# A change to a kernel

A Trainium2 kernel in raw Bass. Each change is traced through the code before it is run; then its result is given, and at the end why.

## The inputs

From the reference program:

~~~python
D_MODEL = 1024
BATCH = 1
SEQ = 256
DEPTH = 2
RET_HEADS = 4
RET_DK = 128
RET_DV = 128
FOX_HEADS = 8
FOX_DH = 64
D_FF = 2816
CHUNK = 128
Q_BLOCK = 128
ROPE_BASE = 10000.0
EPS = 1e-6
RET_QK = RET_HEADS * RET_DK
RET_V = RET_HEADS * RET_DV
FOX_W = FOX_HEADS * FOX_DH
IN_SPLITS = (RET_QK, RET_QK, RET_V, RET_V, FOX_W, FOX_W, FOX_W, FOX_HEADS, D_MODEL, D_MODEL)
IN_COLS = sum(IN_SPLITS)
GRID_W = 64
CTX_LEN = 256
HEAD_DIM = 64
A_Q_HEADS = 16
A_KV_HEADS = 4
A_GROUP = A_Q_HEADS // A_KV_HEADS
WINDOW = 128
BLOCK = 128
B_HEADS = D_MODEL // (2 * HEAD_DIM)
N_EXPERTS = 16
N_GROUPS = 4
GROUP_SIZE = N_EXPERTS // N_GROUPS
TOP_K = 2
GROUP_SCORE_K = 2
D_EXPERT = D_MODEL // 2
ROPE_THETA = 10000.0
N_A_LAYERS = (DEPTH + 1) // 2
N_B_LAYERS = DEPTH // 2
DEEPNORM_ALPHA = (2 * DEPTH) ** 0.25
DEEPNORM_BETA = (8 * DEPTH) ** -0.25
LN_EPS = 1e-6
SUBLN_EPS = 1e-5
NEG_INF = -1e30
ATTN_SCALE = HEAD_DIM ** -0.5
F32 = jnp.float32
_drawn_inputs = setup_inputs
def setup_inputs(seed=0):
    out = dict(first_inputs(seed))
    for name, value in second_inputs(seed + 1).items():
        if name != "x":
            out[name + "_2"] = value
    return out
def setup_inputs(seed=0):
    import zlib
    import numpy as np
    out = dict(_drawn_inputs(seed))
    spreads = {}
    factors = {'norm_ffn1': 3.225,
     'ret_norm': 16.758,
     'norm_ffn2': 3.668,
     'b_ada_2': 3.131,
     'sink_a_2': 56.348,
     'lambda_b_2': 6.026,
     'subln_b_2': 124.097,
     'b_forget': 3.361,
     'norm_final': 3.169}
    for name, (base, spread) in spreads.items():
        noise = np.random.default_rng([zlib.crc32(name.encode()), seed]).standard_normal(out[name].shape)
        drawn = base * np.exp(spread * noise) if base else spread * noise
        out[name] = __import__('jax').numpy.asarray(drawn.astype(out[name].dtype))
    for name, factor in factors.items():
        out[name] = (out[name] * factor).astype(out[name].dtype)
    return out
~~~

## The kernel

This version passes the check below. Parts that the changes do not touch are left out, as marked.

~~~python
from contextlib import ExitStack
import numpy as np
import concourse.bass as bass
from concourse import mybir
P = 128
D = 1024
FF = 2816
NE = 16
DE = 512
ALU = mybir.AluOpType
ACT = mybir.ActivationFunctionType
F32 = mybir.dt.float32
F32R = mybir.dt.float32r
U32 = mybir.dt.uint32
AX = mybir.AxisListType.X
# ... lines 16 to 37 left out
    tok = (np.arange(2)[None, :] * P + i[:, None]).astype(np.float32)
# ... lines 39 to 59 left out
    def up(self, event=None, by=1):
        self.n += by
        if event is not None:
            self.also(event)
        return self.handle, by
    def also(self, event):
        assert event not in self.seen, event
        self.seen[event] = self.n
    def at(self, event):
        return self.handle, (1 if self.known is None else self.known[event])
    def last(self):
        return self.handle, self.n
# ... lines 72 to 74 left out
    def wait_ge(self, handle, value):
        if self.met.get(id(handle), 0) < value:
            self.met[id(handle)] = value
            self.e.wait_ge(handle, value)
class Banks:
    def __init__(self, ids):
        self.ids, self.i = ids, 0
    def take(self):
        self.i += 1
        return self.ids[(self.i - 1) % len(self.ids)]
NRAW = 4
SUB = 1024
NSPLIT = 5
AHEAD = NSPLIT - 1
BLOCKS = [(512 * j, 512) for j in range(5)] + [(2560, 256)]
# ... lines 90 to 94 left out
def build(nc, A, out, consts, decay, known):
    with ExitStack() as ctx:
# ... lines 97 to 105 left out
        FR = sb("FR", [P, 8192], F32R)
# ... lines 107 to 109 left out
        HB = sb("HB", [P, 2, D])
        GB = sb("GB", [P, 2, D])
        SC = sb("SC", [P, 13700])
# ... lines 113 to 117 left out
        MK = sb("MK", [P, 384], F32R)
        PS = [ctx.enter_context(nc.psum_tensor(f"PS{i}", [P, 512], F32)) for i in range(8)]
# ... lines 120 to 127 left out
        bias_in, hid_in, fold_in, g1_in, g2_in = ([count(f"{n}{i}") for i in range(2)] for n in (
            "mod_bias_landed", "hidden_rows_landed", "fold_rows_landed", "attention_gate_landed", "expert_gate_landed"))
        x_in, mod_out, gain_in, hd_out, yd_out, yd_end, xg_in, yf_in, yg_in = ([count(f"{n}{i}") for i in range(2)] for n in (
            "x_landed", "mod_stored", "gain_landed", "hd_stored", "yd_stored", "yd_last_stored", "xg_landed",
            "first_results_landed", "second_results_landed"))
        more_pe, more_act, more_dve, more_gate, more_up, more_down, more_xg, more_yd = (count(f"more_{n}") for n in (
            "pe_done", "act_done", "dve_done", "gate_landed", "up_landed", "down_landed", "xg_landed", "yd_stored"))
        C, at = {}, 0
# ... lines 136 to 146 left out
        sink, subln, rbias, lamb, crow = small(16), small(128), small(16), small(256), small(128)
        stat = small(512)
        ccol, csig = small(16), small(16)
        lt, l2, neglam, negsink = small(128), small(2), small(1), small(16)
# ... lines 151 to 156 left out
        X4h = FR[:, 0:4096].rearrange("p (k t) -> p k t", k=8)
        X4l = FR[:, 4096:8192].rearrange("p (k t) -> p k t", k=8)
        rs = [stat[:, t:t + 1] for t in range(2)]
        VX = SC[:, 10240:12288]
        def carve(*widths, at=0, limit=13700):
            pieces = []
            for w in widths:
                pieces.append(SC[:, at:at + w])
                at += w
            assert at <= limit, (at, limit)
            return pieces
        def heads(t, n):
            return t.rearrange("p (h d) -> p h d", h=n)
        def tile(x, t):
            return x[:, :, t * P:(t + 1) * P]
        def half_of(t, v):
            return t[:, 512 * v:512 * v + 512]
        bank = {}
        freed = [[] for _ in range(8)]
        chunks, parts, of = [], [], {}
# ... lines 177 to 179 left out
        def plan(name, w, k0, nk, c0, ncol, gain, whole=False):
            n, ks, mine = len(chunks), max(1, SUB // ncol), []
            chunks.append((w, k0, nk, c0, ncol, gain))
            for k in range(0, nk, ks):
                mine.append(len(parts))
                if whole:
                    whole_parts.add(len(parts))
                else:
                    splits.append(len(parts))
                parts.append((n, k, min(ks, nk - k)))
            span.append((mine[0], mine[-1]))
            of.setdefault(name, []).extend(mine)
            return mine
# ... lines 193 to 233 left out
        def hi_parts(e, q, m, most=NSPLIT):
            for _ in range(min(most, until(m) - split_hi[0])):
                i = split_hi[0]
                j = splits[i]
                split_hi[0] += 1
                n = parts[j][0]
                q.wait_ge(raw_in[n % NRAW].handle, 16 * (n // NRAW + 1))
                if i >= NSPLIT:
                    q.wait_ge(*pe.at(f"used {splits[i - NSPLIT]}"))
                for c, g in chunk_cuts(j):
                    e.activation(HI[:, i % NSPLIT, c], raw_of(j)[:, c], ACT.Copy,
                                 scale=1.0 if g is None else g).then_inc(*hi_done.up())
                hi_done.also(j)
        def lo_parts(e, q, m, most=NSPLIT):
            for _ in range(min(most, until_low(m) - split_lo[0])):
                i = split_lo[0]
                j = splits[i]
                split_lo[0] += 1
                q.wait_ge(*hi_done.at(j))
                for c, g in chunk_cuts(j):
                    hi = HI[:, i % NSPLIT, c].bitcast(F32)
                    if g is None:
                        e.tensor_tensor(LO[:, i % NSPLIT, c], raw_of(j)[:, c], hi, ALU.subtract).then_inc(*lo_done.up())
                    else:
                        e.scalar_tensor_tensor(LO[:, i % NSPLIT, c], raw_of(j)[:, c], g, hi, ALU.mult,
                                               ALU.subtract).then_inc(*lo_done.up())
                lo_done.also(j)
        def load_chunks(e, q, m, end=None):
# ... lines 262 to 288 left out
        def pe_free(q, b):
            for c, event in freed[b]:
                q.wait_ge(*c.at(event))
        def pe_gemm(e, q, name, w, k0, nk, c0, ncol, xh, xl, tiles, banks, first, last, gain=None):
# ... lines 293 to 312 left out
        def pe_proj(e, q, name, w, c0, ncol, xh, xl, tiles, banks, gain=None):
            if ncol > 256:
                pe_gemm(e, q, name, w, 0, 4, c0, ncol, xh[:, 0:4, :], xl[:, 0:4, :], tiles, banks, True, False, gain)
                pe_gemm(e, q, name, w, 4, 4, c0, ncol, xh[:, 4:8, :], xl[:, 4:8, :], tiles, banks, False, True, gain)
# ... lines 317 to 323 stand in the diff
                for m in mine:
                    n, k, kk = parts[m]
# ... lines 326 to 340 left out
        def pe_turn(e, q, name, srcs, rot):
            b = pe_bank(q, name, rot)
            pe_free(q, b)
            for k, s in enumerate(srcs):
                x = e.matmul(PS[b][:, k * P:k * P + P], s, ident, start=True, stop=True, is_transpose=True)
            x.then_inc(*pe.up(name))
            return b
        def blocks(src, n=4, at=0):
            return [src[:, (at + k) * P:(at + k + 1) * P] for k in range(n)]
        def every(src, n, at=0):
            x = src.rearrange("p (q k) -> p k q", k=n)
            return [x[:, at + k, :] for k in range(4)]
        def turned(name, m=4):
            return PS[bank[name]][:, 0:m * P].rearrange("p (k c) -> p k c", k=m)
        def act_hi(e, q, name, dst, m=4):
            q.wait_ge(*pe.at(name))
            e.activation(dst, turned(name, m), ACT.Copy).then_inc(*act.up(f"{name} hi"))
        def dve_lo(e, q, name, dst, hi, m=4):
            q.wait_ge(*act.at(f"{name} hi"))
            e.tensor_tensor(dst, turned(name, m), hi.bitcast(F32), ALU.subtract).then_inc(*dve.up(f"{name} lo"))
# ... lines 361 to 433 left out
                e.tensor_tensor(rs[t], rs[t], C["half"].to_broadcast([P, 1]), ALU.pow).then_inc(
                    *pool.up(f"{s} rs {t}"))
# ... lines 436 to 619 left out
        side = {(0, 0): 0, (0, 1): 1, (0, 2): 0, (1, 0): 0, (1, 1): 0, (1, 2): 1}
# ... lines 621 to 658 left out
        def dve_ada(e, q, s, groups, stage):
            for l, g in groups:
                v = side[l, g]
                for k in range(8):
                    if s not in SPLIT_FROM:
                        lo_parts(e, q, of[f"ada {l}{g}{k}"][0])
                    yield
                q.wait_ge(*pe.at(f"ada {l}{g}"))
                q.wait_ge(*bias_in[v].at(f"bias {l}{g}"))
                e.tensor_tensor(stage[v], PS[5][:, :], stage[v], ALU.add).then_inc(*dve.up(f"mod {l}{g}"))
        def sp_ada(e, q, s, groups):
            for l, g in groups:
                for k in range(8):
# ... lines 672 to 678 stand in the diff
# ... lines 679 to 1165 left out
                e.tensor_tensor(ss, ss, C["half"].to_broadcast([P, 4]), ALU.pow).then_inc(*pool.up(f"{s} ret rs {t}"))
# ... lines 1167 to 1184 left out
        def act_row(e, q, landed, event, l, which, sec, dst):
            q.wait_ge(*mod_out[side[l, sec // 2]].at(f"mod {l}{sec // 2}"))
            e.dma_start(dst, spread_rows(MOD[l, which:which + 1, 1024 * sec:1024 * sec + 1024])).then_inc(
                *landed.up(event, by=16))
# ... lines 1189 to 1220 left out
        def dve_last_x(e, q):
# ... lines 1222 to 1228 left out
            e.reduce_sum(l2, lt2, AX).then_inc(*dve.up("lambda sums"))
        def dve_small(e, q):
            q.wait_ge(*act.at("lambda exp"))
# ... lines 1232 to 1238 stand in the diff
            for t in range(2):
                q.wait_ge(*dve.at(f"last ms {t}"))
                e.tensor_tensor(rs[t], rs[t], C["half"].to_broadcast([P, 1]), ALU.pow).then_inc(
# ... lines 1242 to 1269 left out
        def act_fold_rows(e, q, s, l, secs, which, G, B):
            act_row(e, q, fold_in[which], None, l, which, secs[0], G)
            act_row(e, q, fold_in[which], f"{s} fold rows {which}", l, which, secs[1], B)
# ... lines 1273 to 1306 left out
            e.tensor_tensor(mv(g, 1), mv(g, 1), C["half"].to_broadcast([P, 1]), ALU.pow).then_inc(
                *pool.up(f"{s} rstd {g}"))
# ... lines 1309 to 1319 left out
        def dve_rope(e, q, src, nh, t, ta, tb, event):
# ... lines 1321 to 1326 left out
            for half in range(2):
# ... lines 1328 to 1352 stand in the diff
            q.wait_ge(*dve.at(f"{s} {ready}"))
            for h in range(2):
                b = pe_turn(e, q, f"{s} oT {t}{h}", blocks(HBS[t % 2], 4, 4 * h), rot)
# ... lines 1356 to 1362 stand in the diff
                    pe_hidden_T(e, q, s, (2, 3), HBS, rot2)
                q.wait_ge(*dve.at(f"{s} hT {g}1 lo"))
# ... lines 1365 to 1371 stand in the diff
                bb = [pe_bank(q, f"{s} p{blk} {t}", rot) for t in range(4)]
# ... lines 1373 to 1380 left out
                if last is not None:
# ... lines 1382 to 1401 stand in the diff
                        else:
                            e.matmul(B[:, 0:256], qq, kk[:, 256:512], start=True, stop=True).then_inc(
                                *pe.up(f"{s} qk {u}"))
# ... lines 1405 to 1438 stand in the diff
            act_hidden_T(e, q, s, (0, 1, 2, 3))
            def turn_in(blk):
# ... lines 1441 to 1447 stand in the diff
                for m in of[f"{s} p{blk}"]:
# ... lines 1449 to 1451 left out
                for t in range(4):
                    src = PS[bank[f"{s} p{blk} {t}"]][:, :]
                    q.wait_ge(*pe.at(f"{s} p{blk} {t}"))
                    if t >= 2:
# ... lines 1456 to 1466 stand in the diff
                        e.activation(a_v[:, 256 * t:256 * t + 256], src[:, 256:512], ACT.Copy).then_inc(
                            *act.up(f"{s} v {t}"))
                if blk == A_BLOCKS[1]:
                    q.wait_ge(*dve.at("lambda sums"))
# ... lines 1471 to 1510 stand in the diff
            lo_parts(e, q, of[f"{s} p2"][0])
# ... lines 1512 to 1514 left out
            for blk in A_BLOCKS:
                for m in of[f"{s} p{blk}"]:
                    lo_parts(e, q, m)
                for t in range(2):
# ... lines 1519 to 1523 left out
                    before = f"{s} tok {blk}{t}"
# ... lines 1525 to 1599 stand in the diff
        O_TILES = [(0, 1, 2, 3), (0, 1)]
        O_FROM = ["qa", "qb"]
# ... lines 1602 to 1609 stand in the diff
            for h in range(2):
# ... lines 1611 to 1613 left out
                    freed[bb[i]] = [(dve, f"{s} gated {t}{h}")]
# ... lines 1615 to 1621 stand in the diff
                act_fold_rows(e, q, s, l, (4, 3), w, *o_fold[w])
            hi_parts(e, q, of[f"{s} p0"][0])
# ... lines 1624 to 1690 left out
        x_g, x_y, x_fold = [x_g0, x_g1], [x_y0, x_y1], [(x_f0, x_f2), (SC[:, 10628:11652], SC[:, 11652:12676])]
        x_fold_t = SC[:, 12676:13700]
# ... lines 1693 to 1766 left out
        def further(e, q, l, mine, one, first=None, end=None, i=0):
# ... lines 1768 to 1782 left out
                        e.inc_swdge_sem([c.handle], [c.n - n], mode="add")
# ... lines 1784 to 1897 left out
        def pe_down(e, q, name, w, xh, xl, banks):
            for k0 in (0, 2):
                for m in plan(name, w, k0, 2, 0, D, None):
# ... lines 1901 to 1903 left out
                    for h in range(2):
                        if k == 0:
                            pe_free(q, banks[h])
                        o, hh, ll = PS[banks[h]][:, :], half_of(hi[:, 0, :], h), half_of(lo[:, 0, :], h)
# ... lines 1908 to 1912 left out
# ... lines 1913 to 1919 stand in the diff
            m, = plan(f"{s} router", ("w_router_2",), 0, 8, 0, 16, None)
# ... lines 1921 to 1999 left out
        def act_moe(e, q, l):
# ... lines 2001 to 2017 left out
            e.activation(x_z[0][:, 0:16 * NT], PS[bank[f"{s} scores"]][:, 0:16 * NT], ACT.Exp, scale=-1.0).then_inc(
                *act.up(f"{s} exp"))
            for t in range(NT):
# ... lines 2021 to 2028 stand in the diff
# ... lines 2029 to 2035 left out
            for i in range(NE + 1):
# ... lines 2037 to 2042 stand in the diff
                    act_hi(e, q, f"{s} pT {i - 1}", x_pT[(i - 1) % 2][0])
# ... lines 2044 to 2073 left out
            if l == 0:
# ... lines 2075 to 2080 stand in the diff
            q.wait_ge(*dve.at(f"{s} weights"))
            e.activation(ya, ya, ACT.Copy, scale=x_s2[:, 12 + t:13 + t]).then_inc(*act.up(f"{s} first {t}"))
# ... lines 2083 to 2208 left out
        def dve_moe(e, q, l):
# ... lines 2210 to 2220 left out
            if l == 1:
# ... lines 2222 to 2224 left out
                q.wait_ge(*gain_in[1].at("g o1"))
            dve_list(e, q, l)
            for _ in dve_ada(e, q, s, X_FILL[l], x_stage):
                pass
# ... lines 2229 to 2235 stand in the diff
                    dve_lo(e, q, f"{s} pT {i - 1}", x_pT[(i - 1) % 2][1], x_pT[(i - 1) % 2][0])
# ... lines 2237 to 2337 left out
        b_k4 = b_k.rearrange("p (n t) -> p n t", n=8)
# ... lines 2339 to 2349 stand in the diff
                    b = pe_turn(e, q, f"{s} tT {blk}{t}", blocks(b_tok[t]), rot2)
                    freed[b] = [(act, f"{s} tT in {blk}{t}")]
            for blk in range(6):
                tiles = b_tiles(blk)
# ... lines 2354 to 2361 left out
                    pe_by_tile(e, q, f"{s} p{blk}", ("wqkv_b_2", 0), 512 * blk, X4h, X4l, tiles, bb, ready)
                else:
                    pe_proj(e, q, f"{s} p{blk}", ("wqkv_b_2", 0), 512 * blk, 512, X4h, X4l, tiles, bb)
                for t in tiles:
                    if blk >= 4:
# ... lines 2367 to 2375 stand in the diff
            n = 16
            for i in range(n + 6):
                if i < n:
                    t, h = i // 8, i % 8
                    for m in range(2):
                        b = pe_bank(q, f"{s} qk {i}{m}", rot3)
                        pe_free(q, b)
# ... lines 2383 to 2388 stand in the diff
                    b = pe_turn(e, q, f"{s} pT {u}", blocks(b_p[u % 3]), rot3)
# ... lines 2390 to 2402 left out
                if i - 6 == 7:
                    pe_out_T(e, q, s, 0, "normed 0", rot3)
# ... lines 2405 to 2411 stand in the diff
            def turn_in(blk):
                for t in b_tiles(blk):
                    dst = (b_q4 if blk < 2 else b_k4)[:, 4 * (blk % 2):4 * (blk % 2) + 4, t * P:t * P + P]
                    q.wait_ge(*pe.at(f"{s} tT {blk}{t}"))
                    if blk == 0:
                        q.wait_ge(*pe.at(f"{s} hT 11"))
                    e.activation(dst, turned(f"{s} tT {blk}{t}"), ACT.Copy, scale=0.125 if blk < 2 else 1.0).then_inc(
                        *act.up(f"{s} tT in {blk}{t}"))
# ... lines 2420 to 2425 stand in the diff
                    turn_in(blk - 1)
                for t in b_tiles(blk):
                    src = PS[bank[f"{s} p{blk} {t}"]][:, :]
# ... lines 2429 to 2438 left out
            for i in range(n + 6):
                if i < n:
                    for m in range(2):
                        c = 2 * i + m
                        q.wait_ge(*dve.at(f"{s} nm {i}{m}"))
                        q.wait_ge(*pe.at(f"{s} pT {i - 3}" if i > 2 else f"{s} tT 31"))
# ... lines 2445 to 2450 stand in the diff
                    q.wait_ge(*pe.at(f"{s} pv {u - 2}" if u > 1 else f"{s} tT 33"))
                    e.activation(b_pt[u % 2].rearrange("p (k c) -> p k c", k=4), turned(f"{s} pT {u}"),
                                 ACT.Copy).then_inc(*act.up(f"{s} pT in {u}"))
                if i - 6 == 7:
# ... lines 2455 to 2460 stand in the diff
            q.wait_ge(*dve.last())
            e.scalar_tensor_tensor(b_hid[t], stream(t), mv(t, 0), G, ALU.subtract, ALU.mult).then_inc(*dve.up())
            q.wait_ge(*dve.last())
            e.scalar_tensor_tensor(b_hid[t], b_hid[t], mv(t, 1), B, ALU.mult, ALU.add).then_inc(*dve.up(f"qb hid {t}"))
        def dve_attn_b(e, q):
            s = "qb"
            before = None
            for blk in range(6):
                if blk == 2:
# ... lines 2470 to 2475 stand in the diff
                    if (blk, i) in ((0, 2), (1, 3)):
# ... lines 2477 to 2487 left out
            for i in range(n + 6):
# ... lines 2489 to 2493 left out
                if 0 <= i - 1 < n:
                    u = i - 1
                    s0, s1, ra = b_ss[:, 2 * u:2 * u + 1], b_ss[:, 2 * u + 1:2 * u + 2], b_ra[:, u:u + 1]
                    p0, p1 = (half_of(b_p[u % 3], m) for m in range(2))
                    q.wait_ge(*act.at(f"{s} exp {u}1"))
                    e.reciprocal(s1, s1).then_inc(*dve.up())
                    q.wait_ge(*dve.last())
# ... lines 2501 to 2506 stand in the diff
# ... lines 2507 to 2534 left out
        def pool_attn_b(e, q):
# ... lines 2536 to 2545 left out
            for t in range(2):
                for hh in range(2):
                    ss = stat[:, 480 + 8 * t + 4 * hh:484 + 8 * t + 4 * hh]
                    q.wait_ge(*dve.at(f"{s} ms {t}{hh}"))
# ... lines 2550 to 2566 stand in the diff
# ... lines 2567 to 2661 left out
    _, known = program(None)
    nc, _ = program(known)
    r = _run(nc, [arrays], core_ids=[0])
    return r.results[0]["out_0"]
~~~

## The check

Each version is built for the chip and then run in the instruction-level simulator with its race detector on. The run must end, and the outputs must be finite and agree with the reference within bounds. A version can fail by a data race, a semaphore race, a deadlock, NaN or inf, wrong values, a read of memory that it has not written, or a refusal by the build. The simulator fills memory that was never written with NaN and refuses most reads of bytes that still belong to an earlier tile. The race detector takes semaphore waits and drains, with what follows from them, as order. Queue order serves between TensorE's matmuls and transposes, except in the row-tile case below; on another engine it does not order a compute instruction's write after an earlier compute instruction's read, whatever the distance. It also counts as data races, when nothing orders them, two engines on one PSUM bank and 32-partition quadrant, reads included; two matmuls from different row tiles of one tiling mode into one bank and quadrant; and two Pool instructions in which different Q7 cores both read or both write the same 16 partitions, the cores being counted from each operand's start partition. A wait on an engine's compute instruction covers its earlier compute instructions. Most reads of SBUF or PSUM bytes last written under another tensor's name are refused, padding included.

## Change 1, to the kernel above

~~~diff
--- before.py
+++ after.py
@@ -317,7 +317,7 @@
             else:
                 pe_gemm(e, q, name, w, 0, 8, c0, ncol, xh, xl, tiles, banks, True, True, gain)
         def pe_by_tile(e, q, name, w, c0, xh, xl, tiles, banks, ready, gain=None):
-            mine = [m for k0 in (0, 4) for m in plan(name, w, k0, 4, c0, 512, gain)]
+            mine = of.get(name) or [m for k0 in (0, 4) for m in plan(name, w, k0, 4, c0, 512, gain)]
             for i, t in enumerate(tiles):
                 ready(t)
                 pe_free(q, banks[i])
@@ -672,7 +672,7 @@
                     for m in of[f"ada {l}{g}{k}"]:
                         load_chunks(e, q, m)
         M_FILL = [[(0, 0), (0, 1)], [(0, 2)]]
-        SPLIT_FROM = {"mix0": 7, "mix1": 4, "qa": 32}
+        SPLIT_FROM = {"mix0": 7, "mix1": 4, "qa": 30, "qb": 0}
         def fills(i):
             return 2 if i < 2 else 1
         def copies(i):
@@ -1232,7 +1232,6 @@
             e.tensor_tensor(neglam, l2[:, 1:2], l2[:, 0:1], ALU.subtract).then_inc(*dve.up())
             q.wait_ge(*dve.last())
             e.tensor_scalar(neglam, neglam, -LAM_INIT, None, ALU.add).then_inc(*dve.up())
-            e.memset(a_stage[0], 0.0).then_inc(*dve.up())
             e.tensor_scalar(negsink, sink, -1.0, None, ALU.mult).then_inc(*dve.up())
             e.tensor_scalar(subln, subln, 1.0 - LAM_INIT, None, ALU.mult).then_inc(*dve.up("small"))
         def pool_last_norm(e, q):
@@ -1328,25 +1327,19 @@
                 e.tensor_tensor(b5[:, :, :, half, :], src5[:, :, :, 1 - half, :],
                                 s4[:, :, half, :].unsqueeze(1).to_broadcast([P, nh, 2, 16]), ALU.mult).then_inc(
                                     *dve.up(event if half else None))
-        def paired(x):
-            return x.rearrange("p (g v d) -> p v g d", g=4, v=2)
-        def grouped(x):
-            return x.rearrange("p (v g d) -> p v g d", v=2, g=4)
-        a_q, a_k, a_v, a_tok0, a_tok1, a_p0, a_p1, a_p2, a_pt0, a_pt1, a_st = carve(
-            4096, 1024, 1024, 512, 512, 512, 512, 512, 512, 512, 900, limit=10628)
-        a_p, a_pt, a_tok = [a_p0, a_p1, a_p2], [a_pt0, a_pt1], [a_tok0, a_tok1, a_pt0, a_pt1]
-        a_stage = [a_st[:, 0:512], a_tok0]
+        a_q, a_k, a_v, a_tok0, a_tok1, a_p0, a_p1, a_p2, a_p3 = carve(4096, 2048, 1024, *[512] * 6, limit=10628)
+        a_hb = [half_of(HB[:, b, :], v) for b in range(2) for v in range(2)]
+        a_p, a_pt = [a_p2, a_p3, *a_hb[2:], *a_hb[:2], a_p0, a_p1], [a_tok0, a_tok1]
+        a_tok = [a_tok0, a_tok1, *a_hb[:2]]
         a_q4 = a_q.rearrange("p (n t) -> p n t", n=8)
-        a_k4 = a_k.rearrange("p (n t) -> p n t", n=2)
+        a_k4 = a_k.rearrange("p (n t) -> p n t", n=4)
         a_nm, a_ss, a_sk = stat[:, 64:128], stat[:, 128:192], stat[:, 192:256]
         HBS = [HB[:, 0, :], HB[:, 1, :]]
         A_BLOCKS = (2, 0, 1)
-        A_FILL = [(1, 0), (1, 2)]
-        def a_head(u):
-            j = u % 16
-            return 4 * (2 * (j // 8) + j % 2) + j // 2 % 4
-        def a_column(u):
-            return 16 * (u // 16) + a_head(u)
+        def twice(x):
+            return x.rearrange("p (n d) -> p n d", n=4).unsqueeze(2).to_broadcast([P, 4, 2, 64])
+        def doubled(x):
+            return x.rearrange("p (n v d) -> p n v d", n=4, v=2)
         def a_keys(t):
             return range(4) if t < 2 else range(2, 4)
         def pe_out_T(e, q, s, t, ready, rot):
@@ -1356,7 +1349,7 @@
                 freed[b] = [(dve, f"{s} oT {t}{h} lo")]
         def pe_attn_a(e, q):
             s = "qa"
-            rot, rot2, fill = Banks([0, 1, 2, 3]), Banks([4, 5, 6, 7]), pe_ada(e, q, s, A_FILL)
+            rot, rot2 = Banks([0, 1, 2, 3]), Banks([4, 5, 6, 7])
             pe_hidden_T(e, q, s, (0, 1), HBS, rot)
             def ready(g):
                 if g == 2:
@@ -1365,7 +1358,7 @@
             def turn_tok(blk):
                 for t in range(4):
                     q.wait_ge(*(pool if t < 2 else act).at(f"{s} tok {blk}{t}"))
-                    b = pe_turn(e, q, f"{s} tT {blk}{t}", blocks(a_tok[t], 2 if blk == 2 else 4), rot2)
+                    b = pe_turn(e, q, f"{s} tT {blk}{t}", blocks(a_tok[t]), rot2)
                     freed[b] = [(act, f"{s} tT in {blk}{t}")]
             last = None
             for blk in A_BLOCKS:
@@ -1382,20 +1375,17 @@
                     turn_tok(last)
                 last = blk
             turn_tok(last)
-            rot3 = Banks([0, 1, 2, 3, 4])
+            rot3 = Banks([0, 1, 2, 3, 4, 5])
             q.wait_ge(*act.at(f"{s} tT in {last}3"))
-            n = 64
-            for i in range(n // 2 + 4):
-                pair = (2 * i, 2 * i + 1)
-                if 2 * i < n:
-                    t = i // 8
+            n = 32
+            for i in range(n + 4):
+                if i < n:
+                    t, m = i // 8, i % 8
+                    pair = (2 * i, 2 * i + 1)
                     for u in pair:
                         pe_free(q, pe_bank(q, f"{s} qk {u}", rot3))
-                    for u in pair:
-                        h = a_head(u)
-                        o = 64 * (h // 4 % 2)
-                        qq = a_q4[o:o + 64, 4 * (h // 8) + h % 4, t * P:t * P + P]
-                        kk = a_k4[o:o + 64, h // 8, :]
+                    for v, u in enumerate(pair):
+                        qq, kk = a_q4[64 * v:64 * v + 64, m, t * P:t * P + P], a_k4[64 * v:64 * v + 64, m // 2, :]
                         B = PS[bank[f"{s} qk {u}"]]
                         if t < 2:
                             e.matmul(B[:, 0:512], qq, kk, start=True, stop=False)
@@ -1405,34 +1395,33 @@
                     for u in pair:
                         b = bank[f"{s} qk {u}"]
                         if t < 2:
-                            m, mask = (PS[b][:, P:256], MK[:, P:256]) if t == 0 else (PS[b][:, 0:P], MK[:, 256:384])
-                            e.matmul(m, MK[:, 0:P], mask, start=False, stop=True).then_inc(*pe.up(f"{s} qk {u}"))
+                            o, mask = (PS[b][:, P:256], MK[:, P:256]) if t == 0 else (PS[b][:, 0:P], MK[:, 256:384])
+                            e.matmul(o, MK[:, 0:P], mask, start=False, stop=True).then_inc(*pe.up(f"{s} qk {u}"))
                         freed[b] = [(act, f"{s} exp {u}")]
-                if i % 2 == 0:
-                    next(fill, None)
-                if 0 <= 2 * i - 2 < n:
-                    for u in (2 * i - 2, 2 * i - 1):
-                        q.wait_ge(*act.at(f"{s} exp {u}"))
-                        b = pe_turn(e, q, f"{s} pT {u}", blocks(a_p[u % 3], len(a_keys(u // 16))), rot3)
-                        freed[b] = [(dve if u % 2 else act, f"{s} pT in {u}")]
-                if 0 <= 2 * i - 4 < n:
-                    for u in (2 * i - 4, 2 * i - 3):
-                        t, h = u // 16, a_head(u)
-                        if u % 8 == 0:
-                            pe_free(q, 6 + h // 8)
-                        q.wait_ge(*(dve if u % 2 else act).at(f"{s} pT in {u}"))
-                        keys = a_keys(t)
-                        for j, k in enumerate(keys):
-                            c = 256 * k + 64 * (h // 4)
-                            x = e.matmul(PS[6 + h // 8][:, 64 * (h % 8):64 * (h % 8) + 64], a_pt[u % 2][:, P * j:P * j + P],
-                                         a_v[:, c:c + 64], start=j == 0, stop=j == len(keys) - 1)
-                        x.then_inc(*pe.up(f"{s} pv {u}"))
-                        if u % 8 == 7:
-                            freed[6 + h // 8] = [(dve, f"{s} half {t}{h // 8}")]
-                if i >= 4 and (i - 4) % 8 == 7 and i < n // 2 + 3:
-                    pe_out_T(e, q, s, (i - 4) // 8, f"half {(i - 4) // 8}1", rot3)
-            for _ in fill:
-                pass
+                if 0 <= i - 4 < n:
+                    j = i - 4
+                    t, m, keys = j // 8, j % 8, a_keys(j // 8)
+                    if m % 4 == 0:
+                        pe_free(q, 6 + m // 4)
+                    q.wait_ge(*act.at(f"{s} pT in {2 * j}"))
+                    q.wait_ge(*dve.at(f"{s} pT in {2 * j + 1}"))
+                    for r, k in enumerate(keys):
+                        c = 256 * k + 64 * (m // 2)
+                        for v in range(2):
+                            x = e.matmul(PS[6 + m // 4][64 * v:64 * v + 64, P * (m % 4):P * (m % 4) + P], a_v[:, c:c + 64],
+                                         a_pt[v][:, P * r:P * r + P], start=r == 0, stop=r == len(keys) - 1)
+                    x.then_inc(*pe.up(f"{s} pv {j}"))
+                    if m % 4 == 3:
+                        name = f"{s} oT {t}{m // 4}"
+                        bank[name] = 6 + m // 4
+                        pe.also(name)
+                        freed[6 + m // 4] = [(dve, f"{name} lo")]
+                if 0 <= i - 3 < n:
+                    for v in range(2):
+                        u = 2 * i - 6 + v
+                        q.wait_ge(*pool.at(f"{s} normed {u}"))
+                        b = pe_turn(e, q, f"{s} pT {u}", blocks(a_p[u % 8], len(a_keys(u // 16))), rot3)
+                        freed[b] = [(dve if v else act, f"{s} pT in {u}")]
         def act_attn_a(e, q):
             s = "qa"
             q.wait_ge(*pe.at("ffn3 done"))
@@ -1441,7 +1430,7 @@
                 for t in range(4):
                     dst = a_k4 if blk == 2 else a_q4[:, 4 * blk:4 * blk + 4, :]
                     q.wait_ge(*pe.at(f"{s} tT {blk}{t}"))
-                    e.activation(dst[:, :, t * P:t * P + P], turned(f"{s} tT {blk}{t}", 2 if blk == 2 else 4),
+                    e.activation(dst[:, :, t * P:t * P + P], turned(f"{s} tT {blk}{t}"),
                                  ACT.Copy, scale=1.0 if blk == 2 else 0.125).then_inc(*act.up(f"{s} tT in {blk}{t}"))
             last = None
             for blk in A_BLOCKS:
@@ -1456,11 +1445,10 @@
                         if last is not None:
                             q.wait_ge(*pe.at(f"{s} tT {last}{t}"))
                         if blk == 2:
-                            e.activation(a_tok[t][:, 0:256], src[:, 0:256], ACT.Copy).then_inc(
+                            e.activation(doubled(a_tok[t]), twice(src[:, 0:256]), ACT.Copy).then_inc(
                                 *act.up(f"{s} tok {blk}{t}"))
                         else:
-                            e.activation(paired(a_tok[t]), grouped(src), ACT.Copy).then_inc(
-                                *act.up(f"{s} tok {blk}{t}"))
+                            e.activation(a_tok[t], src, ACT.Copy).then_inc(*act.up(f"{s} tok {blk}{t}"))
                     if blk == 2:
                         if t < 2:
                             q.wait_ge(*dve.at(f"{s} rope {blk}{t}"))
@@ -1471,40 +1459,39 @@
                     e.activation(l2, l2, ACT.Exp).then_inc(*act.up("lambda exp"))
                 last = blk
             turn_in(last)
-            fill = act_ada(e, q, s, A_FILL, a_stage, lambda c: [pe.at(f"{s} tT 1{t}") for t in range(4)])
-            n = 64
+            n = 32
             q.wait_ge(*dve.at("small"))
-            for i in range(n // 2 + 4):
-                if i % 2 == 0:
-                    next(fill, None)
+            for i in range(n + 4):
                 if i >= SPLIT_FROM[s]:
-                    hi_parts(e, q, of["ada %d%d7" % A_FILL[-1]][0], 1)
-                if 2 * i < n:
+                    hi_parts(e, q, of[f"{s} p1"][-1], 1)
+                if i < n:
+                    c = 2 * i
+                    q.wait_ge(*dve.at(f"{s} nm {i}"))
                     for u in (2 * i, 2 * i + 1):
-                        w, c = P * len(a_keys(u // 16)), a_column(u)
-                        q.wait_ge(*dve.at(f"{s} nm {u}"))
-                        q.wait_ge(*(pe.at(f"{s} pT {u - 3}") if u > 2 else pool.at(f"{s} tok 11")))
-                        e.activation(a_p[u % 3][:, 0:w], PS[bank[f"{s} qk {u}"]][:, 0:w], ACT.Exp, bias=a_nm[:, c:c + 1],
-                                     accum_out=a_ss[:, c:c + 1]).then_inc(*act.up(f"{s} exp {u}"))
-                if 0 <= 2 * i - 2 < n:
-                    u = 2 * i - 2
-                    k = len(a_keys(u // 16))
-                    q.wait_ge(*pe.at(f"{s} pT {u}"))
-                    q.wait_ge(*pe.at(f"{s} pv {u - 2}" if u > 1 else f"{s} tT 12"))
+                        w = P * len(a_keys(u // 16))
+                        if u > 7:
+                            q.wait_ge(*pe.at(f"{s} pT {u - 8}"))
+                        elif u > 5:
+                            q.wait_ge(*pool.at(f"{s} tok 11"))
+                        else:
+                            q.wait_ge(*pe.at(f"{s} tT 13"))
+                        e.activation(a_p[u % 8][:, 0:w], PS[bank[f"{s} qk {u}"]][:, 0:w], ACT.Exp, bias=a_nm[:, u:u + 1],
+                                     accum_out=a_ss[:, u:u + 1]).then_inc(*act.up(f"{s} exp {u}"))
+                    q.wait_ge(*dve.at(f"{s} sink {i}"))
+                    e.activation(a_sk[:, c:c + 2], a_sk[:, c:c + 2], ACT.Exp).then_inc(*act.up(f"{s} sink exp {i}"))
+                j = i - 3
+                if 0 <= j < n:
+                    k = len(a_keys(j // 8))
+                    q.wait_ge(*pe.at(f"{s} pT {2 * j}"))
+                    q.wait_ge(*pe.at(f"{s} pv {j - 1}" if j else f"{s} tT 11"))
                     e.activation(a_pt[0][:, 0:k * P].rearrange("p (k c) -> p k c", k=k),
-                                 turned(f"{s} pT {u}", k), ACT.Copy).then_inc(*act.up(f"{s} pT in {u}"))
-                c = i - 2
-                if 0 <= 2 * c < n and c % 4 == 3:
-                    c = slice(2 * c - 6, 2 * c + 2)
-                    q.wait_ge(*dve.at(f"{s} sink {c.start // 8}"))
-                    e.activation(a_sk[:, c], a_sk[:, c], ACT.Exp).then_inc(*act.up(f"{s} sink exp {c.start // 8}"))
-                if i >= 4 and (i - 4) % 8 == 7 and i < n // 2 + 3:
-                    t = (i - 4) // 8
-                    q.wait_ge(*pe.at(f"{s} p1 3"))
-                    for h in range(2):
-                        act_hi(e, q, f"{s} oT {t}{h}", tile(X4h, t)[:, 4 * h:4 * h + 4, :])
-            for _ in fill:
-                pass
+                                 turned(f"{s} pT {2 * j}", k), ACT.Copy).then_inc(*act.up(f"{s} pT in {2 * j}"))
+                j = i - 4
+                if 0 <= j < 24 and j % 4 == 3:
+                    if j == 3:
+                        q.wait_ge(*pe.at(f"{s} p1 3"))
+                    t, h = j // 8, j // 4 % 2
+                    act_hi(e, q, f"{s} oT {t}{h}", tile(X4h, t)[:, 4 * h:4 * h + 4, :])
         def dve_attn_a(e, q):
             s = "qa"
             dve_hidden_T(e, q, s, (0, 1))
@@ -1525,75 +1512,64 @@
                 if blk == A_BLOCKS[0]:
                     dve_last_x(e, q)
             dve_small(e, q)
-            fill = dve_ada(e, q, s, A_FILL, a_stage)
-            n = 64
-            for i in range(n // 2 + 4):
-                if i % 2 == 0:
-                    next(fill, None)
+            n = 32
+            for i in range(n + 4):
                 if i >= SPLIT_FROM[s]:
-                    lo_parts(e, q, of["ada %d%d7" % A_FILL[-1]][0], 1)
-                if 2 * i < n:
+                    lo_parts(e, q, of[f"{s} p1"][-1], 1)
+                if i < n:
+                    c, m = slice(2 * i, 2 * i + 2), i % 8
                     for u in (2 * i, 2 * i + 1):
-                        c = a_column(u)
-                        nm = a_nm[:, c:c + 1]
                         q.wait_ge(*pe.at(f"{s} qk {u}"))
-                        e.reduce_max(nm, PS[bank[f"{s} qk {u}"]][:, 0:P * len(a_keys(u // 16))], AX, negate=True).then_inc(
-                            *dve.up())
-                        q.wait_ge(*dve.last())
-                        e.tensor_tensor(nm, nm, negsink[:, c % 16:c % 16 + 1], ALU.min).then_inc(*dve.up(f"{s} nm {u}"))
-                if 0 <= 2 * i - 2 < n:
-                    u = 2 * i - 1
-                    k = len(a_keys(u // 16))
+                        e.reduce_max(a_nm[:, u:u + 1], PS[bank[f"{s} qk {u}"]][:, 0:P * len(a_keys(u // 16))], AX,
+                                     negate=True).then_inc(*dve.up())
+                    q.wait_ge(*dve.last())
+                    e.tensor_tensor(a_nm[:, c], a_nm[:, c], negsink[:, 2 * m:2 * m + 2], ALU.min).then_inc(
+                        *dve.up(f"{s} nm {i}"))
+                    q.wait_ge(*dve.last())
+                    e.tensor_tensor(a_sk[:, c], a_nm[:, c], sink[:, 2 * m:2 * m + 2], ALU.add).then_inc(
+                        *dve.up(f"{s} sink {i}"))
+                j = i - 1
+                if 0 <= j < n:
+                    c = slice(2 * j, 2 * j + 2)
+                    q.wait_ge(*act.at(f"{s} sink exp {j}"))
+                    e.tensor_tensor(a_ss[:, c], a_ss[:, c], a_sk[:, c], ALU.add).then_inc(*dve.up())
+                    q.wait_ge(*dve.last())
+                    e.reciprocal(a_ss[:, c], a_ss[:, c]).then_inc(*dve.up(f"{s} den {j}"))
+                j = i - 3
+                if 0 <= j < n:
+                    u, k = 2 * j + 1, len(a_keys(j // 8))
                     q.wait_ge(*pe.at(f"{s} pT {u}"))
-                    q.wait_ge(*pe.at(f"{s} pv {u - 2}" if u > 1 else f"{s} tT 13"))
+                    q.wait_ge(*pe.at(f"{s} pv {j - 1}" if j else f"{s} tT 11"))
                     e.tensor_copy(a_pt[1][:, 0:k * P].rearrange("p (k c) -> p k c", k=k),
                                   turned(f"{s} pT {u}", k)).then_inc(*dve.up(f"{s} pT in {u}"))
-                c = i - 2
-                if 0 <= 2 * c < n and c % 4 == 3:
-                    g, hh, c = c // 4, c // 4 % 2, slice(2 * c - 6, 2 * c + 2)
-                    q.wait_ge(*dve.at(f"{s} nm {8 * g + 7}"))
-                    e.tensor_tensor(a_sk[:, c], a_nm[:, c], sink[:, 8 * hh:8 * hh + 8], ALU.add).then_inc(
-                        *dve.up(f"{s} sink {g}"))
-                c = i - 3
-                if 0 <= 2 * c < n and c % 4 == 3:
-                    g, t, hh, c = c // 4, c // 8, c // 4 % 2, slice(2 * c - 6, 2 * c + 2)
-                    q.wait_ge(*act.at(f"{s} sink exp {g}"))
-                    e.tensor_tensor(a_ss[:, c], a_ss[:, c], a_sk[:, c], ALU.add).then_inc(*dve.up())
-                    q.wait_ge(*dve.last())
-                    e.reciprocal(a_ss[:, c], a_ss[:, c]).then_inc(*dve.up())
-                    q.wait_ge(*dve.last())
-                    q.wait_ge(*pe.at(f"{s} pv {8 * g + 7}"))
-                    if t > 1:
-                        q.wait_ge(*pe.at(f"{s} oT {t - 2}1"))
-                    e.tensor_tensor(heads(half_of(HBS[t % 2], hh), 8), heads(PS[6 + hh][:, :], 8),
-                                    a_ss[:, c].unsqueeze(2).to_broadcast([P, 8, 64]), ALU.mult).then_inc(
-                                        *dve.up(f"{s} half {t}{hh}"))
-                if i >= 4 and (i - 4) % 8 == 7 and i < n // 2 + 3:
-                    t = (i - 4) // 8
-                    for h in range(2):
-                        dve_lo(e, q, f"{s} oT {t}{h}", tile(X4l, t)[:, 4 * h:4 * h + 4, :],
-                               tile(X4h, t)[:, 4 * h:4 * h + 4, :])
-            for _ in fill:
-                pass
+                j = i - 4
+                if 0 <= j < 24 and j % 4 == 3:
+                    t, h = j // 8, j // 4 % 2
+                    dve_lo(e, q, f"{s} oT {t}{h}", tile(X4l, t)[:, 4 * h:4 * h + 4, :],
+                           tile(X4h, t)[:, 4 * h:4 * h + 4, :])
         def pool_attn_a(e, q):
             s = "qa"
             last = None
             for blk in A_BLOCKS:
                 for t in range(2):
                     w = 256 if blk == 2 else 512
-                    dst, a, b = a_tok[t][:, 0:w], a_p0[:, 0:w], a_p1[:, 0:w]
-                    if blk != 2:
-                        dst, a, b = paired(dst), grouped(a), grouped(b)
+                    dst, a, b = a_tok[t], a_p0[:, 0:w], a_p1[:, 0:w]
+                    if blk == 2:
+                        dst, a, b = doubled(dst), twice(a), twice(b)
                     q.wait_ge(*dve.at(f"{s} rope {blk}{t}"))
                     if last is not None:
                         q.wait_ge(*pe.at(f"{s} tT {last}{t}"))
                     e.tensor_tensor(dst, a, b, ALU.add).then_inc(*pool.up(f"{s} tok {blk}{t}"))
                 last = blk
+            for u in range(64):
+                w = P * len(a_keys(u // 16))
+                q.wait_ge(*dve.at(f"{s} den {u // 2}"))
+                e.tensor_scalar(a_p[u % 8][:, 0:w], a_p[u % 8][:, 0:w], a_ss[:, u:u + 1], None, ALU.mult).then_inc(
+                    *pool.up(f"{s} normed {u}"))
         def sp_attn_a(e, q):
             for blk in A_BLOCKS:
                 for m in of[f"qa p{blk}"]:
                     load_chunks(e, q, m)
-            sp_ada(e, q, "qa", A_FILL)
         (o_t0, o_t1, o_u0, o_u1, o_u2, o_u3, o_f0, o_f1, o_f2, o_f3) = carve(*[1024] * 10, limit=10628)
         o_gate, o_u, o_fold = [[SC[:, 10628:11652], SC[:, 11652:12676]], [SC[:, 12676:13700]]], [o_u0, o_u1, o_u2, o_u3], [(o_f0, o_f1), (o_f2, o_f3)]
         O_W = [("wo_a_2", 0), ("wo_b_2", 0)]
@@ -1602,8 +1578,8 @@
         def pe_attn_out(e, q, l):
             s, tiles, rot = f"o{l}", O_TILES[l], Banks([0, 1, 2, 3, 4, 6, 7])
             def ready(t):
-                if t == tiles[-1] and h == 0:
-                    pe_out_T(e, q, O_FROM[l], t, ("half 31", "normed 1")[l], rot)
+                if l and t == tiles[-1] and h == 0:
+                    pe_out_T(e, q, O_FROM[l], t, "normed 1", rot)
                 q.wait_ge(*dve.at(f"{O_FROM[l]} oT {t}1 lo"))
                 if t > 1 and h == 1:
                     pe_hidden_T(e, q, f"m{l}", (t - 2,), HBS, rot)
@@ -1615,7 +1591,7 @@
             return rot
         def act_attn_out(e, q, l):
             s, tiles, t = f"o{l}", O_TILES[l], O_TILES[l][-1]
-            q.wait_ge(*dve.at(("qa half 31", "qb normed 1")[l]))
+            q.wait_ge(*(dve.at("qb normed 1") if l else pe.at("qa pv 31")))
             for g in ((0, 2), (1, 2))[l]:
                 q.wait_ge(*mod_out[side[1, g]].at(f"mod 1{g}"))
             for w in range(len(tiles) // 2):
@@ -1913,7 +1889,7 @@
                         elif h == 1:
                             x.then_inc(*pe.up())
                     pe.also(f"used {m}")
-        X_FILL = [[(1, 1)], []]
+        X_FILL = [[(1, 0)], []]
         x_stage = [x_fold_t[:, 0:512], None]
         def pe_moe(e, q, l, rot):
             s, NT = f"m{l}", X_TILES[l]
@@ -2021,8 +1997,6 @@
                 q.wait_ge(*hd_out[t % 2].at(f"{s} hid {t}"))
             for w in range(NT // 2):
                 act_row(e, q, g2_in[w], f"{s} gate {w}", l, w, 5, HBS[w])
-                if l == 0:
-                    act_fold_rows(e, q, s, 1, (1, 0), w, *x_fold[w])
             def gather_hi(i):
                 if i < 2:
                     q.wait_ge(*pe.at(f"{s} logits"))
@@ -2037,6 +2011,9 @@
                 if i == 1:
                     for _ in fill:
                         pass
+                if l == 0 and i == 3:
+                    for w in range(2):
+                        act_fold_rows(e, q, s, 1, (1, 0), w, *x_fold[w])
                 if i:
                     if i > 2:
                         q.wait_ge(*pe.at(f"{s} y {i - 3}1 0"))
@@ -2075,6 +2052,10 @@
                 hi_parts(e, q, of["qb p0"][0])
             for t in range(2):
                 act_add_up(e, q, l, t)
+        def act_gates(e, q):
+            return act_ada(e, q, "qb", B_FILL[:1], b_stage, lambda v: [dve.at("m0 fold 1")])
+        def act_rest(e, q):
+            return act_ada(e, q, "qb", B_FILL[1:], b_stage, lambda v: [mod_out[0].at("mod 11"), dve.at("qb hid 3")])
         def act_add_up(e, q, l, t):
             s, ya = f"m{l}", x_pair[t % 2][0]
             q.wait_ge(*yf_in[t % 2].at(f"{s} y {t}"))
@@ -2229,7 +2210,7 @@
             gather_lo(0)
             for i in range(NE + 1):
                 if l == 0 and i == 4:
-                    q.wait_ge(*mod_out[0].at("mod 11"))
+                    q.wait_ge(*mod_out[0].at("mod 10"))
                 if l == 0 and i in (4, 6):
                     dve_fold(e, q, s, i // 6, *x_fold[i // 6], x_fold_t)
                 if i:
@@ -2339,11 +2320,18 @@
         b_v = [XC[:, 0, :], XC[:, 1, :], VX[:, 0:1024], VX[:, 1024:2048]]
         b_nm, b_ss, b_ra = stat[:, 64:96], stat[:, 96:128], stat[:, 128:144]
         b_hid = [SC[:, 0:1024], HB[:, 0, :]]
+        b_stage = [x_fold_t[:, 0:512], SC[:, 12288:12800]]
+        B_FILL, B_GAP = [(1, 1), (1, 2)], 5
         def b_tiles(blk):
             return (0, 1) if blk < 2 else (0, 1, 2, 3)
         def pe_attn_b(e, q):
             s = "qb"
-            rot, rot2 = Banks([0, 1, 2, 3]), Banks([4, 5, 6, 7])
+            rot, rot2 = Banks([0, 1, 2, 3]), Banks([4, 6, 7])
+            for k0 in (0, 4):
+                plan(f"{s} p0", ("wqkv_b_2", 0), k0, 4, 0, 512, None)
+            gates, rest = pe_ada(e, q, s, B_FILL[:1]), pe_ada(e, q, s, B_FILL[1:])
+            for _ in range(B_GAP):
+                next(gates)
             def turn_tok(blk):
                 for t in b_tiles(blk):
                     q.wait_ge(*(pool if t < 2 else act).at(f"{s} tok {blk}{t}"))
@@ -2367,9 +2355,14 @@
                         freed[bb[t]] = [(act, f"{s} v {blk}{t}")]
                     else:
                         freed[bb[t]] = [(dve, f"{s} rope {blk}{t}") if t < 2 else (act, f"{s} tok {blk}{t}")]
+                if blk < 8 - B_GAP:
+                    next(gates)
+                if blk == 8 - B_GAP:
+                    for _ in gates:
+                        pass
                 if 0 < blk < 5:
                     turn_tok(blk - 1)
-            rot3 = Banks([0, 1, 2, 3, 4, 5])
+            rot3 = Banks([0, 1, 2, 3, 4])
             q.wait_ge(*act.at(f"{s} tT in 33"))
             for t in range(4):
                 q.wait_ge(*act.at(f"{s} v 5{t}"))
@@ -2383,6 +2376,7 @@
                         e.matmul(PS[b][:, :], b_q4[64 * m:64 * m + 64, h, t * P:t * P + P], b_k4[64 * m:64 * m + 64, h, :],
                                  start=True, stop=True).then_inc(*pe.up(f"{s} qk {i}{m}"))
                         freed[b] = [(act, f"{s} exp {i}{m}")]
+                next(rest, None)
                 if 0 <= i - 2 < n:
                     u = i - 2
                     q.wait_ge(*dve.at(f"{s} weighed {u}"))
@@ -2405,7 +2399,8 @@
         def act_attn_b(e, q):
             s = "qb"
             q.wait_ge(*pe.at("m0 done"))
-            act_row(e, q, g1_in[0], "o1 gate 0", 1, 0, 2, o_gate[1][0])
+            gates, rest = act_gates(e, q), act_rest(e, q)
+            next(gates)
             act_hidden_T(e, q, s, (0, 1))
             for t in (2, 3):
                 act_add_up(e, q, 0, t)
@@ -2420,6 +2415,9 @@
             for blk in range(6):
                 if blk == 2:
                     act_hidden_T(e, q, s, (2, 3))
+                if blk == 5:
+                    for _ in gates:
+                        pass
                 for m in of[f"{s} p{blk}"]:
                     hi_parts(e, q, m)
                 if 0 < blk < 5:
@@ -2445,6 +2443,11 @@
                         e.activation(half_of(b_p[i % 3], m), PS[bank[f"{s} qk {i}{m}"]][:, :], ACT.Exp,
                                      bias=b_nm[:, c:c + 1], accum_out=b_ss[:, c:c + 1]).then_inc(
                                          *act.up(f"{s} exp {i}{m}"))
+                if i == 0:
+                    next(rest)
+                if i == 14:
+                    for _ in rest:
+                        pass
                 if 0 <= i - 2 < n:
                     u = i - 2
                     q.wait_ge(*pe.at(f"{s} pT {u}"))
@@ -2455,6 +2458,9 @@
                     q.wait_ge(*pe.at(f"{s} p5 3"))
                     for h in range(2):
                         act_hi(e, q, f"{s} oT 0{h}", tile(X4h, 0)[:, 4 * h:4 * h + 4, :])
+                if i == 18:
+                    q.wait_ge(*mod_out[1].at("mod 12"))
+                    act_row(e, q, g1_in[0], "o1 gate 0", 1, 0, 2, o_gate[1][0])
         def dve_modulate_b(e, q, t):
             G, B = x_fold[0]
             q.wait_ge(*pool.at(f"m0 rstd {t}"))
@@ -2470,6 +2476,9 @@
                     lo_parts(e, q, of[f"{s} p2"][0])
                     dve_modulate_folded(e, q, s, "m0", 1, HBS, *x_fold[1], lambda t: q.wait_ge(*pe.at(f"{s} hT 01")))
                     dve_hidden_T(e, q, s, (2, 3))
+                if blk == 4:
+                    for _ in dve_ada(e, q, s, B_FILL[:1], b_stage):
+                        pass
                 if blk == 5:
                     dve_norms(e, q, "m0", "m0 again", (0, 1))
                 for i, m in enumerate(of[f"{s} p{blk}"]):
@@ -2501,6 +2510,9 @@
                     e.scalar_tensor_tensor(ra, s0, neglam, s1, ALU.mult, ALU.mult).then_inc(*dve.up())
                     q.wait_ge(*dve.last())
                     e.scalar_tensor_tensor(p0, p1, ra, p0, ALU.mult, ALU.add).then_inc(*dve.up(f"{s} weighed {u}"))
+                if i == 12:
+                    for _ in dve_ada(e, q, s, B_FILL[1:], b_stage):
+                        pass
                 u = i - 4
                 if 0 <= u < n and u % 4 == 3:
                     t, hh = u // 8, u // 4 % 2
@@ -2550,17 +2562,23 @@
                     e.tensor_tensor(ss, ss, C["half"].to_broadcast([P, 4]), ALU.pow).then_inc(
                         *pool.up(f"{s} rs {t}{hh}"))
         def sp_attn_b(e, q):
-            for m in of["qb p0"]:
-                load_chunks(e, q, m, parts[of["qb p2"][0]][0])
+            gates = [m for k in range(8) for m in of["ada 11%d" % k]]
+            for m in of["qb p0"] + gates[:B_GAP]:
+                load_chunks(e, q, m, parts[of["qb p1"][0]][0])
             for t in range(2):
                 q.wait_ge(*yf_in[t].at(f"m0 y {t}"))
                 q.wait_ge(*yg_in[t].at(f"m0 y {t}"))
+            if B_GAP < 8:
+                load_chunks(e, q, gates[B_GAP])
             for blk in range(6):
                 if blk == 4:
                     q.wait_ge(*dve.at("o0 x 3"))
                     sp_ffn_gains(e, q, 0, "m0 again")
                 for m in of[f"qb p{blk}"]:
                     load_chunks(e, q, m)
+                if blk and B_GAP + blk < 8:
+                    load_chunks(e, q, gates[B_GAP + blk])
+            sp_ada(e, q, "qb", B_FILL[1:])
         def sp_end(e, q):
             for t in range(2):
                 q.wait_ge(*dve.at(f"m1 x {t}"))
~~~

### Trace

1. Hunks in order.
- 317: `pe_by_tile` reuses an existing plan.
- 672: `SPLIT_FROM` qa 30, new "qb".
- 1232: `a_stage[0]` memset removed.
- 1328: new SC carve; `a_p` has 8 slots (four in HB); `a_pt` = `a_tok0/1`; `a_tok[2:]` in HB[:,0]; `a_k4` n=4; `twice`, `doubled`.
- 1356–1405: PE drops the ada fill; `rot3` banks 0–5; pv writes transposed output into PS[6], PS[7]; pT waits on pool "normed".
- 1441–1471: ACT doubled K, 8-slot exp, per-pair sink exp, `act_hi` from PS[6/7].
- 1525: DVE nm, sink, den per pair; Pool scales `a_p`; `sp_ada` removed.
- 1602, 1615: o0 no longer turns; waits "qa pv 31".
- 1913–2229: `X_FILL` (1,0); fold rows at i==3; `act_gates`, `act_rest`; DVE waits "mod 10".
- 2339–2550: qb carries ada (1,1), (1,2) on PS[5]; `b_stage`; "o1 gate 0" moved to i==18; SP loads.

2. Space. Carve: 4096+2048+1024+6·512 = 10240 ≤ 10628. `stat` columns 64:256 are unchanged. `b_stage[1]` = SC 12288:12800 lies just past `VX` (ends 12288).

3. Head layout. q is no longer permuted, so block m of `a_q4` holds heads 2m (rows 0–63) and 2m+1 (rows 64–127). Their kv head is 2m//4 = m//2; `a_k4[.., m//2, :]` holds that kv head twice through `doubled`. `c = 256*k + 64*(m//2)` picks the same head of V. For m=7: heads 14, 15, kv 3, `negsink[:,14:16]`. Column u = 16t+2m+v matches `a_nm[:, u]`. Indices agree.

4. qk row tiles. u=2i uses rows 0–63, u=2i+1 rows 64–127, each in its own bank. Order of `rot3` takes: i=0: 0,1; i=1: 2,3; i=2: 4,5; i=3: qk 0,1, pT0/1 on 2,3; i=4: qk 4,5, pT2/3 on 0,1. Six is even and takes come in pairs, so v=0 always gets an even bank. `pe_free` waits for the ACT/DVE reader, which follows the earlier PE writer. No row-tile conflict.

5. Deadlock in the loop? PE i=4 pT 2 on bank 0 needs "exp 6" (ACT i=3, needs "nm 3", DVE i=3, needs "qk 7", issued at PE i=3). It also needs "normed 2" ← "den 1" (DVE i=2). PE i=5 qk 10 on bank 2 needs "pT in 0" (ACT i=3). pv j=0 at PE i=4 needs "pT in 0/1"; "pT in 2" (ACT i=4) needs "pv 0" and "pT 2", both PE i=4, pv first. ACT exp u waits "pT u−8", issued at PE i−1. Every wait points backwards.

6. pv accumulation. v=0 writes partitions 0–63, v=1 64–127 of one bank, each with `start=r==0`. The Trainium skill, "PSUM — Partial Sum Buffer", states that a first matmul clears bits only in the quadrants it writes, so the two groups are independent. A later m clears bits of finished columns but keeps their data. Both use rows 0–127, differing only in column tile. Readers: j=3 → `act_hi` "oT 00" at ACT i=7, then `dve_lo`; PE meanwhile writes bank 7 (m=4..7). j=8 `pe_free(6)` waits "oT 00 lo". For t=3, `j < 24` leaves banks 6, 7 to o0; `act_attn_out` and its DVE half are left out, `freed` holds "oT 30 lo"/"oT 31 lo", and `ready` waits "oT 31 lo".

7. PSUM qk readers: DVE `reduce_max` u, then ACT exp after "nm i", which covers both reductions. Ordered.

8. First writes of `a_p`. u=0,1: `a_p2/3`, fresh. u=2,3: HB[:,1], last read by hT turns, covered by "tT 13". u=4,5: HB[:,0] = `a_tok[2:]`, read by "tT 12/13". u=6,7: `a_p0/1`, read by pool "tok 11". Do `a_tok[2:]` writes in HB[:,0] clash with hT of tile 2? ACT runs `act_hidden_T(0..3)` first and waits on PE "p2 t". Closed. Reuse: exp u waits "pT u−8", which followed "normed u−8". `a_pt` first writes wait "tT 11", the last reader of `a_tok0/1`.

9. Statistics. `a_sk` is written by DVE, exp'd in place by ACT after "sink i"; den waits "sink exp j", which follows both exps on ACT, covering `a_ss`. The DVE "sink" reads `a_nm` after `dve.last()`. Pool reads `a_ss[:,u]` after "den". Pool's `tensor_scalar` operands all start at partition 0 in SBUF, so each core keeps its own 16 partitions. The exp bias is −max(score, sink), so the denominator is at least 1; finite despite the large sinks.

10. Broadcast operands. `twice(src[:,0:256])` is a PSUM read with a step-0 dim, [P,4,2,64], three free dims; the destination names each element once. The Pool add has the same shapes. Legal on what is printed.

11. Moved modulation groups. (1,0) is now computed in m0 with `x_stage[0]` = `x_fold_t[:,0:512]`; `side[1,0]` = 0. Fold rows at ACT i==3 wait `mod_out[0]` "mod 10" inside `act_row` (secs 1, 0 → group 0). `dve_fold` at i=4 uses `x_fold_t` after "mod 10" was stored. Do the fold rows overwrite live data? `x_fold[1]` = SC 10628:12676 is `o_gate[0][0:2]`, formerly written earlier in `act_moe`; later is no worse. `fold_in` events were already named "m0 fold rows w".

12. Who needs (1,1)? `act_attn_out` l=1 waits groups (1,2) of layer 1: "mod 11", "mod 12", both now produced in qb. For l=0 it waits `mod_out[side[1,g]]` "mod 1g" for `g in ((0, 2), (1, 2))[l]`, i.e. g=0 and g=2: "mod 10" and "mod 12". That line is unchanged context.

13. That wait tested. Before, `A_FILL = [(1,0),(1,2)]` produced "mod 10" and "mod 12" within qa, before o0. Now "mod 10" is produced in `act_moe(0)` and "mod 12" in `act_attn_b` at i==14. Which engine stores them? `act_ada` is an ACT generator taking the stage and waits; the store to MOD follows DVE "mod lg". Its body is left out. Whichever queue issues the store, it needs DVE "mod 10", from `dve_moe(0)`, which waits PE "ada 10" in `pe_moe(0)`.

14. The cycle. ACT in `act_attn_out(0)` stops at `wait_ge(mod_out[0].at("mod 10"))` before `act_fold_rows`, `hi_parts(of["o0 p0"][0])` and the `act_hi` of tile 3. PE `ready(3)` waits DVE "qa oT 31 lo", whose `dve_lo` waits ACT "oT 31 hi". The qa loop issues hi only for `j < 24`, so that hi lies after the blocked wait. PE therefore never reaches `pe_moe(0)`; "ada 10" is never raised, and ACT cannot issue the bias load for it either. The events exist in `known`, so `at` resolves and the build gives plain counter values; `mod_out[0]` never reaches the value. In the first pass `at` returns 1, which affects nothing.

15. Remaining places. qb banks exclude 5 in `rot`, `rot2`, `rot3`. `b_stage[1]` overlaps `x_fold[1][1]` (to 12676) and `b_stage[0]` (from 12676); its load waits "qb hid 3" and "mod 11". The gate row at i==18 into 12676:13700 waits "mod 12". Part order: p0 planned first, five gates, then interleaved; SP follows it. `pe_ada`, `until` and `load_chunks` are left out. The removed memset served `a_stage` only.

16. Weighing. The attention rewrite closes on every printed line. The wait for "mod 10" and "mod 12" at the head of `act_attn_out(0)` is met only by work that lies later on ACT's and PE's own queues, on every schedule. Nothing earlier was found. The run is expected to hang at o0.

Verdict before the run: it deadlocks (chance of passing: 6 in 100).

### Result

The version deadlocked.

~~~text
DeadlockException: Deadlock detected!
simulate(): machine quiescent with 45 timeline(s) still parked — deadlock:
  core 0 I-14894: parked on SemWait { wait: SyncWait { sync_type: semaphore, id: 128, ant_name: Some("mod_stored0"), wait_mode: sem_ge_imm, wait_value: Some(96), wait_reg: None }, receive_overhead_ns: 4 }
  core 0 I-19335: parked on SemWait { wait: SyncWait { sync_type: semaphore, id: 104, ant_name: Some("weight_hi_done"), wait_mode: sem_ge_imm, wait_value: Some(713), wait_reg: None }, receive_overhead_ns: 7 }
  core 0 I-21773: parked on SemWait { wait: SyncWait { sync_type: semaphore, id: 102, ant_name: Some("dve_done"), wait_mode: sem_ge_imm, wait_value: Some(653), wait_reg: None }, receive_overhead_ns: 35 }
  core 0 I-22798: parked on SemWait { wait: SyncWait { sync_type: semaphore, id: 105, ant_name: Some("weight_lo_done"), wait_mode: sem_ge_imm, wait_value: Some(714), wait_reg: None }, receive_overhead_ns: 0 }
  core 0 I-7453: parked on SemWait { wait: SyncWait { sync_type: semaphore, id: 102, ant_name: Some("dve_done"), wait_mode: sem_ge_imm, wait_value: Some(639), wait_reg: None }, receive_overhead_ns: 29 }
[cut]
~~~

## Trying a fix

Steps 12 to 14 found this fault. I-14894 is parked on `mod_stored0` for 96, the "mod 10" wait of `act_attn_out(0)`. With `a_stage` gone, layer 0 needs neither stored-group wait, so a repair drops both there and keeps layer 1's. The message is cut.

~~~diff
--- before.py
+++ after.py
@@ -1593,5 +1593,5 @@
             s, tiles, t = f"o{l}", O_TILES[l], O_TILES[l][-1]
             q.wait_ge(*(dve.at("qb normed 1") if l else pe.at("qa pv 31")))
-            for g in ((0, 2), (1, 2))[l]:
+            for g in ((), (1, 2))[l]:
                 q.wait_ge(*mod_out[side[1, g]].at(f"mod 1{g}"))
             for w in range(len(tiles) // 2):
~~~

At layer 0 ACT now goes on to the fold rows and tile 3's halves, so PE can reach "ada 10". `act_row` keeps its own wait on each group it reads, and "qa pv 31" covers the old attention buffers. The removed wait likely guarded only staging. What remains is a fault hidden behind the hang: the moved stages, the chunk order in qb, or bank 5, whose helpers are left out. A pass is more likely than not. Chance of passing: 77 in 100.

The patched version passed the check.

The run confirms that the patched version ends and agrees with the reference, though it was not run on a chip. The patch cures the fault and keeps the whole change; layer 0 gives up only two waits that guarded stages now removed. The try reads 96 as "mod 10" outright; that value rests on `act_ada`, which is left out, so the reading is likely. The moved stages passed only together with the rest.

## Why change 1 failed

The rule comes from the code: a `wait_ge` blocks its queue until the count is reached, so it cannot be met by work queued behind it. In the passing kernel `A_FILL = [(1, 0), (1, 2)]` produced both groups within qa. The wait kept the fold rows off the stages: `a_tok0` at SC 6144 lies in `o_f0`, `a_st` at 9728 in `o_f3`. A chip would hang too (not run); the Trainium skill, "Debugging Trainium Hangs", lists unsatisfiable semaphore waits as a cause of hangs.

The trace in hindsight. Steps 12 to 14 decided it: an unchanged wait was tested against the moved producers. Step 6 says "`act_attn_out` and its DVE half are left out"; its head, with the deciding wait, is printed. Step 14 closed the cycle through the `act_hi` of tile 3, whose line is left out; the message shows a park on "weight_hi_done" at 713, so the DVE link is likely `lo_parts` waiting for `hi_parts`. Steps 13 and 15 rested on the left-out `act_ada`, `pe_ada` and `load_chunks`. The patched version keeps the rest of the change, so the conclusions of steps 2 to 11 hold in the simulator. No second fault showed.

To carry over. When a change moves the producer of a named event to a later phase, list every wait on that event, unchanged lines included, and check that none stands, on its own queue, ahead of work that the producer depends on, directly or through other queues.
